# A change to a kernel

A Trainium2 kernel in Tile for eight cores. Each change is traced through the code before it is run; then its result is given, and at the end why.

## The inputs

From the reference program:

~~~python
D_MODEL = 1024
BATCH = 1
SEQ = 512
DEPTH = 2
GRID_W = 64
CTX_LEN = 256
HG_WIDTH = D_MODEL // 2
HG_HEADS = HG_WIDTH // 128
HG_DK = HG_WIDTH // HG_HEADS
HG_DV = HG_DK
ML_WIDTH = D_MODEL - HG_WIDTH
ML_HEADS = 4
ML_DK = ML_WIDTH // ML_HEADS // 2
ML_DV = ML_WIDTH // ML_HEADS
ML_CONV = 3
MIX_WIDTH = HG_WIDTH + ML_WIDTH
PROJ_DIM = 5 * HG_WIDTH + 2 * ML_HEADS * ML_DK + 2 * ML_WIDTH + 4 * ML_HEADS
CHUNK = 64
D_FF = 2816
N_EXPERTS = 8
TOP_K = 2
D_EXPERT = D_FF // TOP_K
DEEPNORM_ALPHA = (2 * DEPTH) ** 0.25
DEEPNORM_BETA = (8 * DEPTH) ** -0.25
LN_EPS = 1e-5
RMS_EPS = 1e-6
kernel_name = "hgrn2_mlstm_hybrid_dit_moe"
_drawn_inputs = setup_float32
def setup_float32(seed: int = 0) -> dict:
    key = jax.random.key(0)
    ks = jax.random.split(key, 24)
    nrm = jax.random.normal
    f32 = jnp.float32
    n_dense = (DEPTH + 1) // 2
    n_moe = DEPTH // 2
    d_in = D_MODEL ** -0.5
    ig_b = 0.1 * nrm(ks[10], (DEPTH, 2, 1, ML_HEADS), f32)
    fg_b = jnp.linspace(3.0, 6.0, ML_HEADS, dtype=f32) + 0.1 * nrm(ks[11], (DEPTH, 2, 1, ML_HEADS), f32)
    return {
        "x": nrm(ks[0], (BATCH, SEQ, D_MODEL), f32),
        "c": nrm(ks[1], (BATCH, D_MODEL), f32),
        "ctx": nrm(ks[2], (BATCH, CTX_LEN, D_MODEL), f32),
        "c_ctx": nrm(ks[3], (D_MODEL,), f32),
        "w_ada": 0.5 * d_in * nrm(ks[4], (DEPTH, D_MODEL, 6 * D_MODEL), f32),
        "b_ada": 0.02 * nrm(ks[5], (DEPTH, 6 * D_MODEL), f32),
        "w_in": d_in * nrm(ks[6], (DEPTH, D_MODEL, PROJ_DIM), f32),
        "ml_conv_w": (ML_CONV ** -0.5) * nrm(ks[7], (DEPTH, ML_CONV, 2 * ML_HEADS * ML_DK), f32),
        "ml_conv_b": 0.02 * nrm(ks[8], (DEPTH, 2 * ML_HEADS * ML_DK), f32),
        "hg_lower_bound": 0.1 * nrm(ks[9], (DEPTH, 2, HG_WIDTH), f32),
        "ml_gate_bias": jnp.concatenate([ig_b, fg_b], axis=2),
        "hg_norm": 1.0 + 0.05 * nrm(ks[12], (DEPTH, HG_HEADS, HG_DV), f32),
        "ml_norm": 1.0 + 0.05 * nrm(ks[13], (DEPTH, ML_HEADS, ML_DV), f32),
        "w_out": DEEPNORM_BETA * (MIX_WIDTH ** -0.5) * nrm(ks[14], (DEPTH, MIX_WIDTH, D_MODEL), f32),
        "ln_g": 1.0 + 0.05 * nrm(ks[15], (DEPTH, 2, D_MODEL), f32),
        "ln_b": 0.02 * nrm(ks[16], (DEPTH, 2, D_MODEL), f32),
        "ffn_w_gate_up": d_in * nrm(ks[17], (n_dense, D_MODEL, 2 * D_FF), f32),
        "ffn_w_down": DEEPNORM_BETA * (D_FF ** -0.5) * nrm(ks[18], (n_dense, D_FF, D_MODEL), f32),
        "router_w": d_in * nrm(ks[19], (n_moe, D_MODEL, N_EXPERTS), f32),
        "router_b": 0.01 * nrm(ks[20], (n_moe, N_EXPERTS), f32),
        "moe_w_gate_up": d_in * nrm(ks[21], (n_moe, N_EXPERTS, D_MODEL, 2 * D_EXPERT), f32),
        "moe_w_down": DEEPNORM_BETA * (D_EXPERT ** -0.5) * nrm(ks[22], (n_moe, N_EXPERTS, D_EXPERT, D_MODEL), f32),
    }
def setup_float32(seed=0):
    import zlib
    import numpy as np
    out = dict(_drawn_inputs(seed))
    spreads = {}
    factors = {'ctx': 6.237,
     'c_ctx': 4.363,
     'b_ada': 4.366,
     'ml_conv_b': 8.0,
     'hg_lower_bound': 23.779,
     'hg_norm': 8.0,
     'ml_norm': 8.0,
     'router_b': 47.431}
    for name, (base, spread) in spreads.items():
        noise = np.random.default_rng([zlib.crc32(name.encode()), seed]).standard_normal(out[name].shape)
        drawn = base * np.exp(spread * noise) if base else spread * noise
        out[name] = __import__('jax').numpy.asarray(drawn.astype(out[name].dtype))
    for name, factor in factors.items():
        out[name] = (out[name] * factor).astype(out[name].dtype)
    return out
def setup_inputs():
    return {k: jnp.asarray(v).astype(jnp.bfloat16) for k, v in setup_float32(0).items()}
~~~

## The kernel

This version passes the check below. Parts that the changes do not touch are left out, as marked.

~~~python
import contextlib
import ml_dtypes
import numpy as np
import concourse.bass as bass
import concourse.tile as tile
from concourse import mybir
F32 = mybir.dt.float32
BF = mybir.dt.bfloat16
U8 = mybir.dt.uint8
ALU = mybir.AluOpType
AF = mybir.ActivationFunctionType
RG = [list(range(8))]
# ... lines 13 to 15 left out
T = 768
LN32 = float(np.log(32.0))
MASKED = (1, 2, 4, 8)
SCAN = (
    """
ms K K2 f:0 f:1 F pp:1 O z c:0 q:0 w:0 q:1 w:1 proj:2:0 l0:0 proj:2:1 l0:1 L0 w:2 O2:1 O2:0 v:0
L:1 p:0 v:1 cv:0 vc:0 c:1
# ... lines 23 to 32 stand in the diff
L:1 p:0 v:1 cv:0 vc:0 c:1
L:2 p:1 v:2 vc:1 cv:1 c:2
# ... lines 35 to 43 stand in the diff
    mybir.EngineType.PE,
    mybir.EngineType.Activation,
    mybir.EngineType.DVE,
    mybir.EngineType.Pool,
    mybir.EngineType.SP,
# ... lines 49 to 59 left out
def _consts(nc):
# ... lines 61 to 63 left out
    for nts in ((0, 1), (2, 3, 4, 5)):
        for ab in range(2):
            for nt in nts:
                for q in range(8):
                    own[part, 16 * nt + 8 * ab + (7 - q if ab else q)] = 1.0
# ... lines 69 to 80 left out
    for h in MASKED + DIRECT:
        same = (i[:, None] // (2 * h)) == (i[None, :] // (2 * h))
        jf = (i[:, None] % (2 * h)) < h
        isec = (i[None, :] % (2 * h)) >= h
        masks.append((same & jf & isec).astype(np.uint8))
# ... lines 86 to 106 left out
def kernel(tc, ins, outs):
# ... lines 108 to 117 left out
    with es:
        P1 = es.enter_context(tc.tile_pool(name="consts", bufs=1))
        W = es.enter_context(tc.tile_pool(name="weights", bufs=1))
        FW = es.enter_context(tc.tile_pool(name="ffnw", bufs=7))
        A = es.enter_context(tc.tile_pool(name="acts", bufs=1))
        PS = es.enter_context(tc.tile_pool(name="psum", bufs=1, space=bass.MemoryType.PSUM))
        def ps(name):
            return PS.tile([128, 512], F32, name=name, tag="ps", bufs=5)
        def lv(name):
            return PS.tile([128, 512], F32, name=name, tag="lv", bufs=3)
        V, S, G, TE, SP = nc.vector, nc.scalar, nc.gpsimd, nc.tensor, nc.sync
        def mm(out, lhsT, rhs, start, stop, **kw):
            TE.matmul(out=out, lhsT=lhsT, rhs=rhs, start=start, stop=stop, **kw)
        def gate(dst, src):
            G.tensor_copy(dst, src)
# ... lines 133 to 135 left out
        def busy(n, w, p=None):
            p = lv("busy") if p is None else p
            for _ in range(n):
                mm(p[:, 0:w], onesb[:], onesb[:, 0:1].to_broadcast([128, w]), True, True)
        def vcopy(o, i):
            V.tensor_copy(o, i)
        def scopy(o, i):
            S.activation(o, i, AF.Copy)
        def chunk(name):
            return FW.tile([128, 6144], BF, name=name, tag="ch")
        vrA = P1.tile([28, 128], BF, name="vrA")
        SP.dma_start(out=vrA[8:16, :], in_=ins["c_ctx"][:].rearrange("(k p) -> k p", p=128))
        S.dma_start(out=vrA[0:8, :], in_=ins["c"][0].rearrange("(k p) -> k p", p=128))
        fx = P1.tile([128, 2, 128], BF, name="fx")
        SP.dma_start(out=fx[:], in_=c_fixed[:, :, :])
        S.dma_start(out=vrA[16:28, :], in_=ins["b_ada"][:, :].rearrange("l (k p) -> (l k) p", p=128))
# ... lines 152 to 159 left out
        S.dma_start(out=pm4[:], in_=c_perm[bass.ds(d, 1), :, :, :].rearrange("o p x f -> (o p) x f"))
        perms, idb, ownp = (pm4[:, 0, :], pm4[:, 1, :]), fx[:, 0, :], fx[:, 1, :]
        vrB = P1.tile([90, 128], BF, name="vrB")
        G.dma_start(out=vrB[0:32, :], in_=ins["ln_g"][:, :, :].rearrange("l i (k p) -> (l i k) p", p=128))
        G.dma_start(out=vrB[32:64, :], in_=ins["ln_b"][:, :, :].rearrange("l i (k p) -> (l i k) p", p=128))
        G.dma_start(out=vrB[64:72, :], in_=ins["hg_norm"][:, :, :].rearrange("l h p -> (l h) p"))
        G.dma_start(out=vrB[72:80, :], in_=ins["ml_norm"][:, :, :].rearrange("l h p -> (l h) p"))
        G.dma_start(out=vrB[80:82, :], in_=ins["hg_lower_bound"][:, 0, :])
        cw = ins["ml_conv_w"][:, :, :].rearrange("l t (s c) -> (l t) s c", s=2)
        cb = ins["ml_conv_b"][:, :].rearrange("l (s c) -> l s c", s=2)
        G.dma_start(out=vrB[82:88, :].rearrange("r (s c) -> r s c", s=2), in_=cw[:, :, bass.ds(64 * h, 64)])
        G.dma_start(out=vrB[88:90, :].rearrange("r (s c) -> r s c", s=2), in_=cb[:, :, bass.ds(64 * h, 64)])
        ds2 = P1.tile([128, 2], F32, name="ds2")
        G.dma_start(out=ds2[:], in_=c_dsel[bass.ds(d, 1), :, :].rearrange("o p f -> (o p) f"))
# ... lines 174 to 177 left out
        def load_a(l, after=None):
# ... lines 179 to 184 left out
        def load_b(l, wA, wV, after=None):
# ... lines 186 to 199 left out
        def load_g(l, after=None):
            w = ins["w_in"][l].rearrange("(k p) n -> p k n", p=128)
            wG = W.tile([128, 8, 2, 512], BF, name=f"wG{l}", tag="wG")
            if after is not None:
                gate(wG[0:1, 0, 0, 0:1], after)
            SP.dma_start(out=wG[:, :, 0, :], in_=w[:, :, 2048:2560])
            SP.dma_start(out=wG[:, :, 1, :], in_=w[:, :, 3600:4112])
            return wG
        def load_o(l):
            wO = W.tile([128, 8, 1024], BF, name=f"wO{l}", tag="wG")
# ... lines 210 to 215 left out
        def load_ffn(c, after=None):
            ch = chunk("ffc")
# ... lines 218 to 230 left out
        def warm(func, src):
            dm = A.tile([1, 1], F32, name="dm", tag="dm", bufs=4)
            S.activation(dm[:], src, func, bias=epsc[0:1, 0:1], scale=0.0)
# ... lines 234 to 272 left out
        with tc.collective(replica_groups=RG, shared_outs=[malls[0][:]], sems=1) as cc:
            (recv,) = cc.sems
            inc = cc.remote_dma_broadcast_einops(malls[0][:], mrow0[:], remote_sem=recv, repeat="R p f -> S p R f")
            lwa = load_a(0, mrow0[0:1, 0:1])
            cc.wait_inc(recv, inc, acquire=[malls[0][:]])
        cf = P1.tile([128, 385], F32, name="cf")
        G.dma_start(out=cf[:], in_=c_f32[:, :])
        idf, upper, negm = cf[:, 0:128], cf[:, 128:256], cf[:, 256:384]
        mk = P1.tile([128, 6, 128], U8, name="mk")
        G.dma_start(out=mk[:], in_=c_mask[:, :, :])
# ... lines 283 to 285 left out
        for name, nt in (("ctx", 2), ("x", 4)):
# ... lines 287 to 292 left out
        wG = load_g(0)
# ... lines 294 to 311 left out
        vc = P1.tile([128, 90], F32, name="vc")
        rwf = P1.tile([128, 8, 8], F32, name="rwf")
# ... lines 314 to 327 left out
        def tap_consts():
            for l in range(2):
                c0, c2 = vc[:, 82 + 3 * l : 83 + 3 * l], vc[:, 84 + 3 * l : 85 + 3 * l]
# ... lines 331 to 345 left out
        def own_tokens():
            for half in range(2):
                pxo = ps("pxo")
                for k in range(4):
                    mm(pxo[:, 96 * k : 96 * k + 96], xo[:, 512 * half + 128 * k : 512 * half + 128 * k + 128], ownp[0:96, 0:96], True, True)
                V.tensor_copy(xrt[:, 4 * half : 4 * half + 4, :], pxo[:, 0:384].rearrange("p (k t) -> p k t", k=4))
# ... lines 352 to 357 left out
        def lncol(l, i):
            o = (l * 2 + i) * 8
            return vc[:, o : o + 8], vc[:, 32 + o : 40 + o]
        gpr = {}
        def fold(l, i, l2, m_shift, m_scale):
            g, b = lncol(l, i)
            t = P1.tile([128, 2, 2, 8], F32, name=f"gpr{l}{i}")
            G.tensor_tensor(
                t[:, :, 0, :], modc[l2][:, :, 8 * m_scale : 8 * m_scale + 8], g.unsqueeze(1).to_broadcast([128, 2, 8]), ALU.mult
            )
            G.tensor_tensor(
                t[:, :, 1, :], modc[l2][:, :, 8 * m_scale : 8 * m_scale + 8], b.unsqueeze(1).to_broadcast([128, 2, 8]), ALU.mult
# ... lines 370 to 372 left out
        def layer_norm(xr, pv, l, m, i, nctx, ntok):
# ... lines 374 to 376 left out
            pst = ps("pst")
            for half in range(2):
                k0, k1 = 4 * half, 4 * half + 4
                if nctx:
                    V.tensor_tensor(u[:, k0:k1, 0:nctx], pv[half][:, :, 0:nctx], mbc(l, 1, m, k0, k1, nctx), ALU.mult)
                V.tensor_tensor(
                    u[:, k0:k1, nctx:ntok], pv[half][:, :, nctx:ntok], mbc(l, 0, m, k0, k1, ntok - nctx), ALU.mult
                )
                uv = u[:, k0:k1, 0:ntok]
                V.scalar_tensor_tensor(uv, xr[:, k0:k1, 0:ntok], ALPHA, uv, ALU.mult, ALU.add)
                G.tensor_copy(ub[:, k0:k1, 0:ntok], uv)
                S.activation(us[:, k0:k1, 0:ntok], uv, AF.Square)
            for half in range(2):
                for c, src in ((0, ub), (1, us)):
                    for k in range(4 * half, 4 * half + 4):
# ... lines 392 to 399 left out
            if i == 0:
                busy(8, 512)
            st3 = A.tile([128, 3, 96], F32, name="st3", tag="st3")
            mu, rs, t0 = (st3[:, x, 0:ntok] for x in range(3))
            V.tensor_scalar_mul(mu, pst[:, 0:ntok], 1.0 / 1024)
# ... lines 405 to 417 stand in the diff
            return nt
        def modulated(nt, l, i, nctx, ntok, dt, tag):
            hm = A.tile([128, 8, 96], dt, name="hm", tag=tag)
            t = gpr[l, i]
            def cols(c, x, k0, k1, n):
                return t[:, c, x, k0:k1].unsqueeze(2).to_broadcast([128, k1 - k0, n])
            if nctx:
                tmc = A.tile([128, 8, 32], F32, name="tmc", tag="ktok")
                G.tensor_tensor(tmc[:], nt[:, :, 0:nctx], cols(1, 0, 0, 8, nctx), ALU.mult)
                G.tensor_tensor(hm[:, :, 0:nctx], tmc[:], cols(1, 1, 0, 8, nctx), ALU.add)
            nx = ntok - nctx
            tmp = A.tile([128, 5, 64], F32, name="hmt", tag="sq", bufs=2)
            V.tensor_tensor(tmp[:], nt[:, 0:5, nctx:ntok], cols(0, 0, 0, 5, nx), ALU.mult)
            V.tensor_tensor(hm[:, 0:5, nctx:ntok], tmp[:], cols(0, 1, 0, 5, nx), ALU.add)
            for k in range(5, 8):
                S.activation(
                    hm[:, k, nctx:ntok],
                    nt[:, k, nctx:ntok],
# ... lines 436 to 440 left out
        def affine(nt, l, i, ntok):
            x2 = A.tile([128, 8, 96], F32, name="x2", tag="xres", bufs=2)
            g, b = lncol(l, i)
            xv = x2[:, :, 0:ntok]
            G.tensor_tensor(xv, nt[:, :, 0:ntok], g.unsqueeze(2).to_broadcast([128, 8, ntok]), ALU.mult)
            G.tensor_tensor(xv, xv, b.unsqueeze(2).to_broadcast([128, 8, ntok]), ALU.add)
            return x2
        xg = None
        for l in range(2):
# ... lines 450 to 457 left out
            if l == 1:
                hT = A.tile([128, 8, T], BF, name="hT", tag="hT")
            sh = {}
            src = xg if l else xt
            for i in range(2):
                sh["p", 0, i] = ps("pj")
            ph = {}
            def turn(k, part):
                a, b = ((0, 2), (2, 6))[part]
                p = ph[k, part] = (ps if part else lv)("ph")
# ... lines 468 to 504 left out
            Qf, Kf, f1, sgq = (scr[:, 768 * x : 768 * x + 768] for x in range(4))
            QB = [A.tile([128, T], BF, name=f"QB{x}", tag=f"QB{x}") for x in range(2)]
            KB = [A.tile([128, T], BF, name=f"KB{x}", tag=f"KB{x}") for x in range(2)]
            at = A.tile([128, 6, 128], BF, name="at", tag="at")
# ... lines 509 to 513 left out
            ab, lf, cs, Bc, ac, nac, fl = (g6[:, x, :] for x in range(7))
# ... lines 515 to 526 left out
            c0 = 128 * lt0
            def clear():
# ... lines 529 to 536 left out
            def proj(j, i, part=None):
# ... lines 538 to 543 left out
            def proj_both(j):
                for i in range(2):
                    sh["p", j, i] = ps("pj")
# ... lines 547 to 552 left out
            def feat_f(i):
                a, b = seg(i)
                S.activation(sgq[:, a:b], sh["p", 0, i][:, 0 : b - a], AF.Tanh, scale=0.5)
                V.tensor_scalar(Kf[:, a:b], sgq[:, a:b], kfc[:, l, 0:1], kfc[:, l, 1:2], ALU.mult, ALU.add)
                V.tensor_scalar(f1[:, a:b], sgq[:, a:b], kfc[:, l, 2:3], kfc[:, l, 3:4], ALU.mult, ALU.add)
                S.activation(KB[0][:, a:b], Kf[:, a:b], AF.Copy)
            def feat_q(i):
                a, b = seg(i)
                p = sh["p", 1, i]
                sq = A.tile([128, 384], F32, name="sq", tag="sq", bufs=2)
                S.activation(sq[:], p[:, 0 : b - a], AF.Tanh, scale=0.5)
                V.scalar_tensor_tensor(Qf[:, a:b], sq[:], 1.0, p[:, 0 : b - a], ALU.add, ALU.mult)
                S.activation(QB[0][:, a:b], Qf[:, a:b], AF.Copy)
            def fprod():
                fts = [f1]
                for x in range(7):
                    nb = T >> (x + 1)
# ... lines 570 to 572 left out
                    fts.append(fn)
                sh["ft"] = fts
            def halves(t, hh, half, start):
                return t[:, start:T].rearrange("p (b two e) -> p b two e", two=2, e=hh)[:, :, half, :]
            def update(x):
                if x == 1:
                    V.tensor_tensor(Qf[:, c0:T], Qf[:, c0:T], f1[:, c0:T], ALU.mult)
                    return
                hh = 1 << (x - 2)
                nb = T // (2 * hh)
                fv = sh["ft"][x - 2][:, 0 : 2 * nb].rearrange("p (b two) -> p b two", two=2)
                s0 = c0 // (2 * hh)
                qv = halves(Qf, hh, 1, c0)
                V.tensor_tensor(qv, qv, fv[:, s0:, 0].unsqueeze(2).to_broadcast([128, nb - s0, hh]), ALU.mult)
                kv = halves(Kf, hh, 0, 0)
                G.tensor_tensor(kv, kv, fv[:, :, 1].unsqueeze(2).to_broadcast([128, nb, hh]), ALU.mult)
            def casts(x):
                if x == 0:
                    return
                qb, kb = QB[x % 2], KB[x % 2]
                if x == 1:
                    S.activation(qb[:, c0:T], Qf[:, c0:T], AF.Copy)
                elif x == 8:
                    S.activation(kb[:, 0:640], Kf[:, 0:640], AF.Copy)
# ... lines 597 to 605 stand in the diff
                if g < 2 - len(GO):
                    return
                n = g - (2 - len(GO))
                (ga, gb_), pl = GO[n], sh["pl", 0][n]
                for lt in range(ga, gb_):
                    o, t0 = 128 * (lt - ga), 128 * lt
                    mm(pl[:, o : o + 128], KB[0][:, t0 : t0 + 128], QB[0][:, t0 : t0 + 128], True, True)
            def first_rest():
                update(1)
                merge(0)
            def levelmm(x):
                hh = 1 << max(x - 1, 0)
                qb, kb = QB[x % 2], KB[0 if x == 1 else x % 2]
                direct = hh in DIRECT
                if not direct or hh == DIRECT[0]:
                    sh["pl", x] = [lv("pl") for _ in GO]
                tiles = sh["pl", 5 if direct else x]
                for (ga, gb_), pl in zip(GO, tiles):
                    for lt in range(ga, gb_):
                        o, t0 = 128 * (lt - ga), 128 * lt
                        if hh in DIRECT[1:]:
                            for b in range(0, 128, 2 * hh):
                                mm(
                                    pl[b : b + hh, o + b + hh : o + b + 2 * hh],
                                    kb[:, t0 + b : t0 + b + hh],
                                    qb[:, t0 + b + hh : t0 + b + 2 * hh],
# ... lines 632 to 634 left out
                        else:
                            mm(pl[:, o : o + 128], kb[:, t0 : t0 + 128], qb[:, t0 : t0 + 128], True, True)
            def merge(x):
                for (ga, gb_), pl in zip(GO, sh["pl", x]):
                    n = gb_ - ga
                    V.copy_predicated(
                        at[:, ga:gb_, :],
                        mk[:, x, :].unsqueeze(1).to_broadcast([128, n, 128]),
                        pl[:, 0 : 128 * n].rearrange("p (n w) -> p n w", n=n),
                    )
            def level(x):
# ... lines 646 to 651 left out
            def gates_mm():
                pgz = ps("pgz")
# ... lines 654 to 657 left out
            def chain(x):
# ... lines 659 to 696 left out
            def logsig(x):
# ... lines 698 to 711 left out
            def chain_mm(x):
# ... lines 713 to 742 left out
            def maskrow(x):
# ... lines 744 to 751 left out
            def conv(i):
# ... lines 753 to 764 left out
            def conv_silu(i):
# ... lines 766 to 782 left out
            def kt(x):
# ... lines 784 to 788 left out
            def kv(x):
# ... lines 790 to 795 left out
            def stt(lt):
                st = sts[lt % 2]
# ... lines 798 to 819 left out
            def att_e(j):
                i0 = max(j, lt0) * 128
                wdt = T - i0
                if j < 2:
                    et = sh["et", j] = A.tile([128, T], F32, name="et", tag="et", bufs=2)
                else:
                    et = sh["et", j] = (sgq, zc[:, 0:512], zs[:, 0:384], zs[:, 384:768])[j - 2]
# ... lines 827 to 842 left out
                    V.tensor_tensor(mt[:, a:b], psj[:, 0 : b - a], sh["et", j][:, a:b], ALU.mult)
# ... lines 844 to 854 left out
            def att_n(x):
# ... lines 856 to 858 left out
                dn = A.tile([128, 2, 3], F32, name="dn", tag="dn", bufs=2)
                V.scalar_tensor_tensor(dn[:, 0, 0:n], pov[:, :, 128], -1.0, fl[:, ga:gb_], ALU.mult, ALU.max)
                V.tensor_tensor(dn[:, 0, 0:n], dn[:, 0, 0:n], pov[:, :, 128], ALU.max)
                V.reciprocal(dn[:, 1, 0:n], dn[:, 0, 0:n])
                V.tensor_tensor(
                    otok[:, ga:gb_, :], pov[:, :, 0:128], dn[:, 1, 0:n].unsqueeze(2).to_broadcast([128, n, 128]), ALU.mult
                )
                pt = sh["pt", x] = ps("pt")
                for i in range(ga, gb_):
                    mm(pt[:, 128 * (i - ga) : 128 * (i - ga) + 128], otok[:, i, :], idb, True, True)
            def att_ship(x):
                ship(sh["pt", x], 1, *GM[x], (scopy, vcopy))
            def og(y, part):
                if part == 0:
                    sh["pg", y] = ps("pg")
                pgv = sh["pg", y][:, 0:384].rearrange("p (m t) -> p m t", m=4)[:, :, 0:ntok]
                for m in (2 * part, 2 * part + 1):
                    for k in range(8):
                        mm(pgv[:, m, :], wG[:, k, y, 128 * m : 128 * m + 128], ho[:, k, 0:ntok], k == 0, k == 7)
            def og_act(y):
                pgv = sh["pg", y][:, 0:384].rearrange("p (m t) -> p m t", m=4)[:, :, 0:ntok]
                gv = gt[:, 4 * y : 4 * y + 4, 0:ntok]
                nb_ = hnorm[:, 8 * y + 4 * l : 8 * y + 4 * l + 4].unsqueeze(2).to_broadcast([128, 4, ntok])
# ... lines 882 to 893 left out
            def own2(c):
                if l == 0:
                    own_mod(c)
            def consts():
                if l == 0:
                    column_consts()
            def taps():
                if l == 0:
                    tap_consts()
            def consts2():
                if l == 0:
# ... lines 905 to 911 stand in the diff
            for step in SCAN[l].split():
                name, *args = step.split(":")
                ops[name](*(int(x) for x in args))
            warm(AF.Sqrt, snd[0:1, 0, 0:1])
            wO = load_o(l)
            rcv = A.tile([128, 8, 2 * ntok], BF, name="rcv", tag="et", bufs=2)
            with tc.collective(replica_groups=RG, shared_outs=[rcv[:]], sems=1) as cc:
                (recv,) = cc.sems
                inc = cc.remote_dma_broadcast_einops(rcv[:], snd[:], remote_sem=recv, rearrange="R p S f -> S p R f")
                cc.wait_inc(recv, inc, acquire=[rcv[:]])
# ... lines 922 to 928 left out
            for y in range(2):
                for a in range(2):
                    eng = V
                    for s, e in ((0, 2), (2, 6)) if l == 0 else ((0, 4),):
                        eng.tensor_tensor(
# ... lines 934 to 936 left out
            prc = ps("prc")
            for y in range(2):
                m0, m1 = 4 * y, 4 * y + 4
                S.activation(ysq[:, m0:m1, 0:ntok], y32[:, m0:m1, 0:ntok], AF.Square)
                for m in range(m0, m1):
                    mm(prc[0:ntok, m : m + 1], ysq[:, m, 0:ntok], onesb[:, 0:1], True, True)
            yg = A.tile([128, 8, 96], F32, name="yg", tag="t3b")
# ... lines 944 to 949 stand in the diff
            V.reciprocal(rsc[0:ntok, :], rsc[0:ntok, :])
            V.tensor_copy(rsh[0:ntok, 0, :], rsc[0:ntok, :])
            V.tensor_tensor(rsh[0:ntok, 1, :], rsc[0:ntok, :], rsh[0:ntok, 0, :], ALU.subtract)
            yb = A.tile([128, 8, 96], BF, name="yb", tag="at")
            for y in range(2):
                m0, m1 = 4 * y, 4 * y + 4
                pr = ps("pr")
                prv = pr[:, 0:384].rearrange("p (m t) -> p m t", m=4)[:, :, 0:ntok]
                for m in range(4):
                    for x in range(2):
                        mm(
                            prv[:, m, :],
                            rsh[0:ntok, x, m0 + m : m0 + m + 1].to_broadcast([ntok, 128]),
                            idb[0:ntok, 0:ntok],
# ... lines 964 to 967 left out
            pxs = [ps("px") for _ in range(2)]
# ... lines 969 to 981 left out
            nt = layer_norm(xres, pxv, l, 2, 0, nctx, ntok)
            if l == 0:
                h2 = modulated(nt, 0, 0, nctx, ntok, BF, "ho")
                pfo = [ps("pfo") for _ in range(2)]
                pfv = [p[:, 0:384].rearrange("p (m t) -> p m t", m=4) for p in pfo]
                acts = {}
                def up(c):
# ... lines 989 to 995 left out
                    sl = A.tile([128, 2, 96], F32, name="sl", tag="sl", bufs=2)
                    S.activation(sl[:], pguv[:, 0], AF.Tanh, scale=0.5)
                    ac2 = A.tile([128, 2, 96], BF, name="ac2", tag="ac2", bufs=2)
# ... lines 999 to 1014 left out
                x1 = affine(nt, 0, 0, ntok)
                lwa = load_a(1, x1[0:1, 0, 0:1])
                load_b(1, *lwa)
                for c in range(1, 11):
                    up(c)
                    down(c - 1)
                    if c == 1:
                        mown1 = sh["mrow1"]
                        with tc.collective(replica_groups=RG, shared_outs=[malls[1][:]], sems=1) as cc:
                            (recv,) = cc.sems
                            inc = cc.remote_dma_broadcast_einops(
                                malls[1][:], mown1[:], remote_sem=recv, repeat="R p f -> S p R f"
                            )
                            cc.wait_inc(recv, inc, acquire=[malls[1][:]])
                    if c == 8:
                        mods_recv(1)
                        fold(0, 1, 1, 0, 1)
                        fold(1, 0, 1, 3, 4)
                warm(AF.Sqrt, acts[10][0:1, 0, 0:1])
                down(10)
                nt = layer_norm(x1[:], pfv, 0, 5, 1, nctx, ntok)
# ... lines 1036 to 1056 stand in the diff
                for c in range(6):
# ... lines 1058 to 1064 stand in the diff
                    SP.dma_start(out=gu[:, :, 1, 0:wdt], in_=msrc[:, :, 1408 + 256 * c : 1408 + 256 * c + wdt])
                    SP.dma_start(out=wd[:, 0 : wdt // 128, :], in_=mdsrc[:, 2 * c : 2 * c + wdt // 128, :])
                    moe.append((gu, wd))
            else:
                h4 = modulated(nt, 1, 0, 0, 64, F32, "gt")
# ... lines 1070 to 1084 stand in the diff
                V.max(t8[:], lg[:])
                nsum = A.tile([64, 1], F32, name="nsum", tag="nsum")
                V.scalar_tensor_tensor(nsum[:], t8[:, 0:1], -1.0, t8[:, 1:2], ALU.mult, ALU.subtract)
                V.tensor_scalar_mul(nsum[:], nsum[:], 0.5)
                cb_ = A.tile([64, 8], F32, name="cb_", tag="cb_")
# ... lines 1090 to 1096 left out
                hs = big[:, 4096:6144].rearrange("p (k n) -> p k n", k=8)
# ... lines 1098 to 1101 left out
                with tc.collective(replica_groups=RG, shared_outs=[hg_, cg[:]], sems=2) as cc:
                    r0, r1 = cc.sems
                    pat = dict(repeat="R (t p) f -> S (R p) t f", sizes={"t": 4, "p": 16})
                    i0 = cc.remote_dma_broadcast_einops(hg_[:, :, 0:512], hsend[:, 0:512], remote_sem=r0, **pat)
                    i1 = cc.remote_dma_broadcast_einops(cg[:], cb_[:], remote_sem=r1, **pat)
                    i0 += cc.remote_dma_broadcast_einops(hg_[:, :, 512:1024], hsend[:, 512:1024], remote_sem=r0, **pat)
                    cc.wait_inc(r1, i1, acquire=[cg[:]])
                    cc.wait_inc(r0, i0, acquire=[hg_])
                V.tensor_tensor(cg[:], cg[:], selt[:].unsqueeze(1).to_broadcast([128, 4, 8]), ALU.mult)
# ... lines 1111 to 1113 left out
                mskb = A.tile([128, 4], BF, name="mskb", tag="mskb")
                V.tensor_single_scalar(mskb[:], wtk, 0.0, ALU.is_gt)
                psl = ps("psl")
                mm(psl[:, 0:4], upb[:], mskb[:], True, False, skip_group_check=True)
                for t in range(3):
# ... lines 1119 to 1125 stand in the diff
                whl = A.tile([128, 2, 4], BF, name="whl", tag="whl")
# ... lines 1127 to 1132 stand in the diff
                    for t in range(4):
                        V.tensor_scalar(oh[:, t, :], iota[:, s0 : s0 + ns], slot[:, t : t + 1], 1.0, ALU.is_equal, ALU.mult)
                    for kk in range(4):
                        pg = lv("pgh")
                        for k in (2 * kk, 2 * kk + 1):
                            o = ns * (k % 2)
                            for t in range(4):
                                mm(pg[:, o : o + ns], hg_[:, t, 128 * k : 128 * k + 128], oh[:, t, :], t == 0, t == 3)
# ... lines 1141 to 1165 stand in the diff
                        c0 = 128 * (m % 2)
                        pg = lv("pgm")
                        for g in range(2):
                            for k in range(8):
                                mm(pg[:, ns * g : ns * g + ns], gu[:, k, g, c0 : c0 + 128], hs[:, k, 0:ns], k == 0, k == 7)
                        sl = A.tile([128, 256], F32, name="slm", tag="sq", bufs=2)
# ... lines 1172 to 1174 left out
                    def edown(m):
                        _, wd = moe[m // 2]
                        for st in range(nst):
                            for f in range(2):
                                if m == 0:
                                    pds_[st, f] = ps("pdn")
                                mm(
                                    pds_[st, f][:],
                                    actm[:, m, 128 * st : 128 * st + 128],
                                    wd[:, m % 2, 512 * f : 512 * f + 512],
                                    m == 0,
# ... lines 1186 to 1191 stand in the diff
                    edown(10)
                    for st in range(nst):
                        S.activation(ysl[:, st, 0:512], pds_[st, 0][:], AF.Copy, scale=wsl[:, st : st + 1])
                        V.tensor_scalar_mul(ysl[:, st, 512:1024], pds_[st, 1][:], wsl[:, st : st + 1])
                    for f in range(8):
                        pd = lv("pso")
                        for st in range(nst):
                            mm(pd[:], ysl[:, st, 128 * f : 128 * f + 128], oht[:, st, :], st == 0, st == nst - 1)
                        pdv = pd[:].rearrange("p (t r q) -> p r t q", t=4, r=8)
                        mv = moh[f // 4][:, :, f % 4, :].rearrange("p r (t q) -> p r t q", t=4)
                        if s0 == 0:
                            (scopy if f % 2 else vcopy)(mv, pdv)
                        else:
                            V.tensor_tensor(mv, mv, pdv, ALU.add)
                moe_block(0, 256)
                nsel = nc.values_load(cnt[0:1, 0:1], min_val=0, max_val=512)
                with tc.If(nsel > 256):
# ... lines 1209 to 1214 stand in the diff
                with tc.collective(replica_groups=RG, shared_outs=rsv, shared_ins=mov, sems=2) as cc:
                    inc = [
                        cc.remote_dma_broadcast_einops(
                            rsv[x], mov[x], remote_sem=cc.sems[x], reduce="R p (S e) -> S p e", op=ALU.add
# ... lines 1219 to 1221 left out
                    for x in range(2):
                        cc.wait_inc(cc.sems[x], inc[x], acquire=[rsv[x]], acquire_for_writing=[mov[x]])
                nt = layer_norm(x1[:], [rsum[:, 0:4, :], rsum[:, 4:8, :]], 1, 5, 1, 0, 64)
# ... lines 1225 to 1227 left out
                ntv = nt[:, :, 0:64].rearrange("p k (t a q) -> p k a t q", a=2, q=8)
                xsend = A.tile([64, 1024], BF, name="xsendf", tag="xo")
                xf = A.tile([128, 4, 1024], BF, name="xf", tag="hT")
                halves_ = [slice(0, 512), slice(512, 1024)]
                with tc.collective(replica_groups=RG, shared_outs=[xf[:]], sems=2) as cc:
                    incs = []
                    for half in range(2):
                        ptk = ps("ptkf")
                        for k in range(4 * half, 4 * half + 4):
# ... lines 1237 to 1239 left out
                        for k in range(4 * half, 4 * half + 4):
                            mm(ptk[0:64, 128 * (k % 4) : 128 * (k % 4) + 128], xb[:, k, :], idb, True, True)
                        fs = halves_[half]
                        (vcopy if half else scopy)(xsend[:, fs], ptk[0:64, :])
                        inc = 0
                        for a in range(2):
                            inc += cc.remote_dma_broadcast_einops(
                                xf[64 * a : 64 * a + 64, :, fs],
                                xsend[32 * a : 32 * a + 32, fs],
                                remote_sem=cc.sems[half],
                                repeat="R (t q) f -> S (R q) t f",
                                sizes={"t": 4, "q": 8},
                            )
                        incs.append(inc)
                    ov = out[0].rearrange("(t p) f -> p t f", p=128)
                    for half in range(2):
                        fs = halves_[half]
                        cc.wait_inc(cc.sems[half], incs[half], acquire=[xf[:, :, fs]])
                        SP.dma_start(out=ov[0:64, :, fs], in_=xf[0:64, :, fs])
                        for r, eng in enumerate((S, G, SP, S, G, SP, S, G)):
                            eng.dma_start(
                                out=ov[120 - 8 * r : 128 - 8 * r, :, fs], in_=xf[64 + 8 * r : 72 + 8 * r, :, fs]
                            )
~~~

## The check

Each version is built for the chip and then run in the instruction-level simulator with its race detector on. The run must end, and the outputs must be finite and agree with the reference within bounds. A version can fail by a data race, a semaphore race, a deadlock, NaN or inf, wrong values, a read of memory that it has not written, or a refusal by the build. The simulator fills memory that was never written with NaN and refuses most reads of bytes that still belong to an earlier tile. Tile gives a tile its slot at its first write; tiles of one tag take their slots in the order in which the code first writes them, while other ready work may be reordered; a deadlock over slots is found when the kernel is built.

## Change 1, to the kernel above

~~~diff
--- before.py
+++ after.py
@@ -23,10 +23,10 @@
 L:2 p:1 v:2 vc:1 cv:1 c:2
 L:3 p:2 v:3 vc:2 cs:0 c:3
 L:4 p:3 v:4 vc:3 cs:1 c:4
-L:5 p:4 k:0 v:5 vc:4 c:5 kc:0 K3
-L:6 k:1 vc:5 kc:1 mr:0 g:0:0 g:0:1 e:0
-L:7 g:1:0 s:0 mr:1 g:1:1 e:1 ga:0
-L:8 s:1 e:2 kt:0 kt:1 qc ga:1 s:2 kv:0 kv:1 st:0 st:1 e:3 hi:0 hi:1 s:3 st:2 e:4 o:0 st:3 s:4 e:5 st:4 s:5 hs:0 hs:1 n:0 hx:0 o:1 hx:1 n:1 x:0 x:1 M
+L:5 p:4 k:0 v:5 vc:4 c:5 kc:0
+L:6 k:1 vc:5 mr:0 kc:1 g:0:0 mr:1
+L:7 e:0 s:0 g:0:1 e:1 s:1
+L:8 e:2 g:1:0 s:2 kt:0 kt:1 qc e:3 g:1:1 kv:0 kv:1 st:0 st:1 s:3 e:4 hi:0 hi:1 st:2 st:3 s:4 e:5 st:4 o:0 s:5 hs:0 hs:1 o:1 hx:0 n:0 hx:1 n:1 x:0 x:1 M Z K3 ga:0 ga:1
 """,
     """
 ms f:0 f:1 F pp:1 z c:0 q:0 w:0 q:1 w:1 proj:2:0 l0:0 proj:2:1 l0:1 L0 w:2 v:0
@@ -35,9 +35,9 @@
 L:3 p:2 v:3 vc:2 cs:0 c:3
 L:4 p:3 v:4 vc:3 cs:1 c:4
 L:5 p:4 k:0 v:5 vc:4 c:5 kc:0
-L:6 k:1 vc:5 kc:1 mr:0 g:0:0 g:0:1 e:0
-L:7 g:1:0 s:0 mr:1 g:1:1 e:1 ga:0
-L:8 s:1 e:2 kt:0 kt:1 qc ga:1 s:2 kv:0 kv:1 st:0 st:1 e:3 hi:0 hi:1 s:3 st:2 e:4 o:0 st:3 s:4 e:5 st:4 s:5 hs:0 hs:1 n:0 hx:0 o:1 hx:1 n:1 x:0 x:1 M
+L:6 k:1 vc:5 mr:0 kc:1 g:0:0 mr:1
+L:7 e:0 s:0 g:0:1 e:1 s:1
+L:8 e:2 g:1:0 s:2 kt:0 kt:1 qc e:3 g:1:1 kv:0 kv:1 st:0 st:1 s:3 e:4 hi:0 hi:1 st:2 st:3 s:4 e:5 st:4 o:0 s:5 hs:0 hs:1 o:1 hx:0 n:0 hx:1 n:1 x:0 x:1 M Z K3 ga:0 ga:1
 """,
 )
 ORDERED = {
@@ -405,13 +405,20 @@
             V.tensor_tensor(t0, mu, mu, ALU.mult)
             V.scalar_tensor_tensor(t0, pst[:, 128 : 128 + ntok], 1.0 / 1024, t0, ALU.mult, ALU.subtract)
             S.activation(t0, t0, AF.Sqrt, bias=epsc[:, 0:1])
-            V.reciprocal(rs, t0)
             if (l, i) != (1, 1):
                 warm(AF.Tanh, t0[0:1, 0:1])
             nt = A.tile([128, 8, 96], F32, name="nt", tag="t3b")
-            for k0, k1, eng in ((0, 3, V), (3, 6, V), (6, 8, G)):
-                nv = nt[:, k0:k1, 0:ntok]
-                eng.tensor_tensor(nv, u[:, k0:k1, 0:ntok], mu.unsqueeze(1).to_broadcast([128, k1 - k0, ntok]), ALU.subtract)
+            def center(k0, k1, eng):
+                eng.tensor_tensor(
+                    nt[:, k0:k1, 0:ntok],
+                    u[:, k0:k1, 0:ntok],
+                    mu.unsqueeze(1).to_broadcast([128, k1 - k0, ntok]),
+                    ALU.subtract,
+                )
+            center(6, 8, G)
+            center(0, 3, V)
+            V.reciprocal(rs, t0)
+            center(3, 6, V)
             for k0, k1, eng in ((0, 3, V), (3, 6, V), (6, 8, G)):
                 nv = nt[:, k0:k1, 0:ntok]
                 eng.tensor_tensor(nv, nv, rs.unsqueeze(1).to_broadcast([128, k1 - k0, ntok]), ALU.mult)
@@ -597,9 +604,14 @@
                 else:
                     hh = 1 << (x - 1)
                     S.activation(halves(qb, hh, 1, c0), halves(Qf, hh, 1, c0), AF.Copy)
-                    S.activation(halves(kb, hh, 0, c0), halves(Kf, hh, 0, c0), AF.Copy)
+                    if x >= 6:
+                        G.tensor_copy(halves(kb, hh, 0, c0), halves(Kf, hh, 0, c0))
+                    else:
+                        S.activation(halves(kb, hh, 0, c0), halves(Kf, hh, 0, c0), AF.Copy)
             def qcast():
-                S.activation(QB[0][:, c0:T], Qf[:, c0:T], AF.Copy)
+                G.tensor_copy(QB[0][:, c0:T], Qf[:, c0:T])
+            def idle():
+                busy(6, 512)
             def first_mm(g):
                 if g == 0:
                     sh["pl", 0] = [lv("pl") for _ in GO]
@@ -905,7 +917,7 @@
                     late_consts()
                     fold(0, 0, 0, 3, 4)
             ops = dict(
-                proj=proj, f=feat_f, q=feat_q, F=fprod, L=level, z=gates_mm, ms=clear, c=chain, p=chain_mm, K=consts, K2=taps, K3=consts2, l0=first_mm, L0=first_rest, qc=qcast, O2=own2, w=logsig, pp=proj_both, mr=maskrow, cv=conv, cs=conv_silu,
+                proj=proj, f=feat_f, q=feat_q, F=fprod, L=level, z=gates_mm, ms=clear, c=chain, p=chain_mm, K=consts, K2=taps, K3=consts2, l0=first_mm, L0=first_rest, qc=qcast, Z=idle, O2=own2, w=logsig, pp=proj_both, mr=maskrow, cv=conv, cs=conv_silu,
                 k=kshift, kc=kshift_copy, v=vals, vc=vals_copy, kt=kt, kv=kv, st=stt, hi=hg_in, hs=hg_state, hx=hg_ship,
                 e=att_e, s=att_s, o=att_o, n=att_n, x=att_ship, g=og, ga=og_act, M=mods1, O=own,
             )
@@ -944,6 +956,7 @@
             for y in range(2):
                 m0, m1 = 4 * y, 4 * y + 4
                 V.tensor_tensor(yg[:, m0:m1, 0:ntok], y32[:, m0:m1, 0:ntok], gt[:, m0:m1, 0:ntok], ALU.mult)
+            busy(2, 512)
             rsc = A.tile([96, 8], F32, name="rsc", tag="rsc")
             rsh = A.tile([96, 2, 8], BF, name="rsh", tag="rsh")
             S.activation(rsc[0:ntok, :], prc[0:ntok, 0:8], AF.Sqrt, bias=epsc[0:ntok, 1:2], scale=1.0 / 128)
@@ -1036,21 +1049,30 @@
                 hb = modulated(nt, 0, 1, nctx, ntok, BF, "ho")
                 x2 = affine(nt, 0, 1, ntok)
                 xsend = A.tile([96, 1024], BF, name="xsend", tag="xo")
-                for half in range(2):
-                    ptk = ps("ptk")
-                    for k in range(4):
-                        mm(ptk[0:96, 128 * k : 128 * k + 128], hb[:, 4 * half + k, :], idb, True, True)
-                    (vcopy if half else scopy)(xsend[:, 512 * half : 512 * half + 512], ptk[0:96, :])
                 xg = A.tile([128, 6, 1024], BF, name="xg", tag="xt")
-                with tc.collective(replica_groups=RG, shared_outs=[xg[:]], sems=1) as cc:
-                    (recv,) = cc.sems
-                    inc = cc.remote_dma_broadcast_einops(
-                        xg[:], xsend[:], remote_sem=recv, repeat="R (t p) f -> S (R p) t f", sizes={"t": 6, "p": 16}
-                    )
-                    cc.wait_inc(recv, inc, acquire=[xg[:]])
+                with tc.collective(replica_groups=RG, shared_outs=[xg[:]], sems=2) as cc:
+                    incs = []
+                    for half in range(2):
+                        fs = slice(512 * half, 512 * half + 512)
+                        ptk = ps("ptk")
+                        for k in range(4):
+                            mm(ptk[0:96, 128 * k : 128 * k + 128], hb[:, 4 * half + k, :], idb, True, True)
+                        (vcopy if half else scopy)(xsend[:, fs], ptk[0:96, :])
+                        incs.append(
+                            cc.remote_dma_broadcast_einops(
+                                xg[:, :, fs],
+                                xsend[:, fs],
+                                remote_sem=cc.sems[half],
+                                repeat="R (t p) f -> S (R p) t f",
+                                sizes={"t": 6, "p": 16},
+                            )
+                        )
+                    for half in range(2):
+                        fs = slice(512 * half, 512 * half + 512)
+                        cc.wait_inc(cc.sems[half], incs[half], acquire=[xg[:, :, fs]])
                 ho = hb[:, :, 32:96]
                 xres = x2[:, :, 32:96]
-                wG = load_g(1, xg[0:1, 0, 0:1])
+                wG = load_g(1, xg[0:1, 0, 512:513])
                 moe = []
                 msrc = ins["moe_w_gate_up"][0, 0].rearrange("(k p) n -> p k n", p=128)
                 mdsrc = ins["moe_w_down"][0, 0].rearrange("(k p) n -> p k n", p=128)
@@ -1058,7 +1080,7 @@
                     wdt = 256 if c < 5 else 128
                     ch = chunk("moc")
                     if c == 0:
-                        gate(ch[0:1, 0:1], xg[0:1, 0, 0:1])
+                        gate(ch[0:1, 0:1], xg[0:1, 0, 512:513])
                     gu = ch[:, 0:4096].rearrange("p (k g n) -> p k g n", k=8, g=2)
                     wd = ch[:, 4096:6144].rearrange("p (k n) -> p k n", k=2)
                     SP.dma_start(out=gu[:, :, 0, 0:wdt], in_=msrc[:, :, 256 * c : 256 * c + wdt])
@@ -1070,15 +1092,15 @@
                 x1 = affine(nt, 1, 0, 64)
                 h4b = A.tile([128, 8, 64], BF, name="h4b", tag="ho")
                 V.tensor_copy(h4b[:], h4[:, :, 0:64])
+                plg = ps("plg")
+                for k in range(8):
+                    mm(plg[0:64, 0:8], h4[:, k, 0:64], rwf[:, k, :], k == 0, k == 7)
                 hsend = A.tile([64, 1024], BF, name="hsend", tag="xo")
                 for half in range(2):
                     ptk = ps("ptkm")
                     for k in range(4):
                         mm(ptk[0:64, 128 * k : 128 * k + 128], h4b[:, 4 * half + k, :], idb, True, True)
-                    (vcopy if half else scopy)(hsend[:, 512 * half : 512 * half + 512], ptk[0:64, :])
-                plg = ps("plg")
-                for k in range(8):
-                    mm(plg[0:64, 0:8], h4[:, k, 0:64], rwf[:, k, :], k == 0, k == 7)
+                    scopy(hsend[:, 512 * half : 512 * half + 512], ptk[0:64, :])
                 lg = A.tile([64, 8], F32, name="lg", tag="lg")
                 V.tensor_tensor(lg[:], plg[0:64, 0:8], rb[0:64, :], ALU.add)
                 t8 = A.tile([64, 8], F32, name="t8", tag="t8")
@@ -1119,7 +1141,7 @@
                     mm(psl[:, t + 1 : 4], onesb[:], mskb[:, t : t + 1].to_broadcast([128, 3 - t]), False, t == 2, skip_group_check=True)
                 for t in range(4):
                     mm(psl[:, 4:5], onesb[:], mskb[:, t : t + 1], False, t == 3, skip_group_check=True)
-                busy(7, 512)
+                busy(3, 512)
                 V.tensor_tensor(slot, psl[:, 0:4], mskb[:], ALU.mult)
                 cnt = A.tile([1, 1], mybir.dt.int32, name="cnt", tag="cnt")
                 V.tensor_copy(cnt[:], psl[0:1, 4:5])
@@ -1127,6 +1149,7 @@
                 V.tensor_copy(whl[:, 0, :], wtk)
                 V.tensor_tensor(whl[:, 1, :], wtk, whl[:, 0, :], ALU.subtract)
                 moh = [W.tile([128, 8, 4, 64], BF, name="mo", tag=t_) for t_ in ("wG", "wA")]
+                wsl_ = []
                 def moe_block(s0, ns):
                     nst = ns // 128
                     oh = A.tile([128, 4, ns], BF, name="oh", tag="et", bufs=2)
@@ -1141,25 +1164,6 @@
                         (scopy if kk % 2 else vcopy)(
                             hs[:, 2 * kk : 2 * kk + 2, 0:ns], pg[:, 0 : 2 * ns].rearrange("p (k n) -> p k n", k=2)
                         )
-                    oht = A.tile([128, 2, 512], BF, name="oht", tag="et", bufs=2)
-                    pw = ps("pw")
-                    for st in range(nst):
-                        for t in range(4):
-                            for x in range(2):
-                                mm(
-                                    pw[:, st : st + 1],
-                                    oh[:, t, 128 * st : 128 * st + 128],
-                                    whl[:, x, t : t + 1],
-                                    t == 0 and x == 0,
-                                    t == 3 and x == 1,
-                                )
-                    wsl = A.tile([128, 2], F32, name="wsl", tag="wsl")
-                    V.tensor_copy(wsl[:, 0:nst], pw[:, 0:nst])
-                    for st in range(nst):
-                        pt = ps("pot")
-                        for t in range(4):
-                            mm(pt[:, 128 * t : 128 * t + 128], oh[:, t, 128 * st : 128 * st + 128], idb, True, True)
-                        scopy(oht[:, st, :], pt[:])
                     pds_ = {}
                     def eup(m):
                         gu, _ = moe[m // 2]
@@ -1186,6 +1190,26 @@
                                     m == 10,
                                 )
                     eup(0)
+                    oht = A.tile([128, 2, 512], BF, name="oht", tag="et", bufs=2)
+                    pw = ps("pw")
+                    for st in range(nst):
+                        for t in range(4):
+                            for x in range(2):
+                                mm(
+                                    pw[:, st : st + 1],
+                                    oh[:, t, 128 * st : 128 * st + 128],
+                                    whl[:, x, t : t + 1],
+                                    t == 0 and x == 0,
+                                    t == 3 and x == 1,
+                                )
+                    wsl = A.tile([128, 2], F32, name="wsl", tag="wsl")
+                    wsl_.append(wsl)
+                    V.tensor_copy(wsl[:, 0:nst], pw[:, 0:nst])
+                    for st in range(nst):
+                        pt = ps("pot")
+                        for t in range(4):
+                            mm(pt[:, 128 * t : 128 * t + 128], oh[:, t, 128 * st : 128 * st + 128], idb, True, True)
+                        scopy(oht[:, st, :], pt[:])
                     for m in range(1, 11):
                         eup(m)
                         edown(m - 1)
@@ -1209,6 +1233,7 @@
                     moe_block(256, 128)
                     with tc.If(nsel > 384):
                         moe_block(384, 128)
+                warm(AF.Sqrt, wsl_[0][0:1, 0:1])
                 rsum = A.tile([128, 8, 64], BF, name="rsum", tag="at")
                 rsv = [rsum[:, 4 * x : 4 * x + 4, :].rearrange("p k t -> p (k t)") for x in range(2)]
                 mov = [m_[:].rearrange("p r k t -> p (r k t)") for m_ in moh]
~~~

### Trace

1. Hunks in order.
- Both SCAN strings: K3 goes from `L:5` to the end; `ga:0 ga:1` go to the end; `g`, `mr`, `e`, `s`, `o`, `n`, `hx` are permuted; `Z` is new.
- `layer_norm`: `V.reciprocal(rs, t0)` moves between centering operations; `nt` keeps tag `t3b`.
- `casts`: for x of 6 and 7, `kb` is cast on GpSimd. `qcast` also goes to GpSimd. `idle` runs six matmuls into an `lv` tile.
- `busy(2, 512)` is added after `yg`.
- The `xg` exchange is split into halves with two semaphores; two gates read column 512.
- `plg` goes before `ptkm`; both `hsend` copies go to ScalarE.
- `busy(7, 512)` becomes `busy(3, 512)`.
- `moe_block`: `oht`, `pw` and `wsl` go after `eup(0)`; each `wsl` is appended to `wsl_`.
- After the `If`, `warm(AF.Sqrt, wsl_[0][0:1, 0:1])` is added.

2. Does `og_act` read a constant before K3 makes it? It reads `hnorm`. The new tail is `M Z K3 ga:0 ga:1`, so K3 is written first in code order for l = 0. For l = 1 the constants already exist. Whether another step between old and new K3 reads something from `late_consts` cannot be seen, since that body is left out. `fold(0, 0, 0, 3, 4)` writes `gpr[0, 0]`, first read by `modulated(nt, 0, 0, ...)` after the scan. That printed reader is safe.

3. Do delayed `ga` steps exhaust the five `ps` slots? `og(0, 0)` creates one `pg`, `og(1, 0)` another; both stay live to `ga`, leaving three. At the tail, `n:0` creates `pt` 0 and `n:1` creates `pt` 1, released by `x:0` and `x:1`. With two `pg` and two `pt` there are four banks, and K3 or M has one even before the ships finish. `o:0` and `o:1` now precede `n:0`; if each `pov` is a `ps` tile, the two `pg` and two `pov` make four, the fifth serves `pt` 0, and the read of `pov` 0 frees one for `pt` 1. The bodies of `kv`, `hi`, `hs` and `att_o` are left out, so their simultaneous banks cannot be totalled. No printed cycle arises: `ga` needs only `pg` and constants, and no printed attention step needs `gt`.

4. `layer_norm`, by indices: GpSimd centers 6:8, VectorE centers 0:3, then reciprocal, then 3:6. Each of the eight k indices is centered once. The multiplying loop still follows and reads `rs` after its reciprocal. `t0` is written by Sqrt and read by both warm and reciprocal; nothing overwrites it between. Tile's access tracking supplies the cross-engine waits.

5. Are the new GpSimd operands legal? `Qf` and `Kf` are slices of `scr`; `QB` and `KB` are SBUF tiles from pool `A`. Neither copy uses PSUM, which the Trainium skill's PSUM page forbids to GpSimd. For x = 6, hh = 32; for x = 7, hh = 64; the destination and source halves have equal shape. x = 8 takes its unchanged `elif`. The copies go from F32 to BF, as `G.tensor_copy(ub..., uv)` does in `layer_norm`. `qc` in `L:8` overwrites `QB[0]` after the level matmuls that read it in code order, a tracked dependence.

6. `busy`: `p = lv("busy")` is a full [128, 512] F32 bank, each matmul starts and stops, and w = 512 fits the bank. Nothing reads the result. Six or two matmuls on TensorE into one tile stay in program order, and no other engine touches that tile, so no cross-engine collision appears.

7. Split exchange. Half 0 writes `xsend[:, 0:512]` with ScalarE, sends to `xg[:, :, 0:512]` on `cc.sems[0]`; half 1 uses columns 512:1024 and `cc.sems[1]`. Each wait takes `incs[half]` on its own semaphore and acquires the same columns. No increment can meet the other wait. `load_g(1, xg[0:1, 0, 512:513])` and the chunk gate read bytes acquired by the second wait. The 96 source rows remain t = 6 by p = 16. Nothing is left unwritten.

8. `plg` earlier: it reads `h4` and `rwf`, both already written. The two `ptkm` copies put PSUM into SBUF on ScalarE, which is allowed. The reduced busy count changes no data.

9. `moe_block(0, 256)`: nst = 2. The `et` order stays `oh`, then `oht`. `eup(0)` reads `hs` and `gu`, not `oht`, `pw` or `wsl`. `ps` order is `pw`, `pot`, `pot`, then four `pdn` in `edown(0)`; the first three are consumed by copies, leaving room for four. `wsl` is written before the scaling after `edown(10)`, and `oht` before the `pso` matmuls. The move itself holds.

10. The list `wsl_`: how many slots does `wsl` have? `A` is opened with `bufs=1`, and `wsl = A.tile([128, 2], F32, name="wsl", tag="wsl")` passes no bufs. One slot. Block 0 appends tile W0 and writes it. Block 1, inside `with tc.If(nsel > 256):`, calls `moe_block(256, 128)`, which creates W1 under the same tag; its first write is `V.tensor_copy(wsl[:, 0:nst], pw[:, 0:nst])`. The nested block creates W2.

11. When is W0 free? Before the change its last readers were block 0's two scalings, ahead of the `If`. Now `warm(AF.Sqrt, wsl_[0][0:1, 0:1])` is a reader of W0, and it is placed after the `If`. A tile's release depends on all its accessors. Hence W1's write waits for the release, the release waits for warm, and warm follows the block containing W1's write.

12. Could warm be issued before the `If` and break the cycle? Its data are ready early: W0, `epsc`, and a `dm` tile with four slots. Ready work may be reordered, but an `If` is scheduled as a discrete unit whose contents do not interleave with outside work. Once that unit is entered, warm cannot run inside it. Only hoisting warm ahead of the whole unit would save the build, and no printed line asks for that. The value of nsel does not matter, since the slot conflict is met while building both branches.

13. Weighing: the exchange, the reorderings and the GpSimd casts hold on the printed lines; PSUM pressure from late `ga` is partly unseen. The gravest fault is W0 kept alive across an `If` that needs its only slot. The forecast is a slot deadlock found at build, with doubt left for a scheduler that hoists warm ahead of the `If`.

Verdict before the run: it deadlocks (chance of passing: 36 in 100).

### Result

The version deadlocked.

~~~text
concourse.bass_interp.DeadlockException: Deadlock detected!
Tile wsl_3450 (needed by I-3373, BassTileConditionalBlock from kernel.py::1232) is waiting for a slot of tag 'wsl' (without tag= or offset=, a tile's tag is its name) of pool 'acts' (bufs=1); all of that tag's slots are held by wsl_3051.
If the tiles on a line above must be live at the same time, raise bufs= for their tag or give some of them another tag.
Core 0, ins I-4064, InstActivation from kernel.py::233 deadlocked waiting for instruction I-3373, BassTileConditionalBlock from kernel.py::1232 to start in instruction I-4064
Core 0, ins I-4066, InstRemoteDMABroadcastHostgenTriggerAnt from kernel.py::1240 deadlocked waiting for instruction I-4059, InstTensorTensor from kernel.py::1229 to complete in instruction I-4066
Core 0, ins I-4066, InstRemoteDMABroadcastHostgenTriggerAnt from kernel.py::1240 deadlocked waiting for instruction I-3702, InstTensorTensor from kernel.py::1229 to complete in instruction I-4066
Core 0, ins I-4066, InstRemoteDMABroadcastHostgenTriggerAnt from kernel.py::1240 deadlocked waiting for
~~~

## Trying a fix

Steps 10 to 12 found it: `wsl_3051` is W0, `wsl_3450` is W1 in I-3373, the `If`, and I-4064 is the late `warm`. Its source must need no slot inside the `If`; `moh[0]` qualifies and takes no space, unlike a larger `bufs`.

~~~diff
--- before.py
+++ after.py
@@ -1150,5 +1150,4 @@
                 V.tensor_tensor(whl[:, 1, :], wtk, whl[:, 0, :], ALU.subtract)
                 moh = [W.tile([128, 8, 4, 64], BF, name="mo", tag=t_) for t_ in ("wG", "wA")]
-                wsl_ = []
                 def moe_block(s0, ns):
                     nst = ns // 128
@@ -1204,5 +1203,4 @@
                                 )
                     wsl = A.tile([128, 2], F32, name="wsl", tag="wsl")
-                    wsl_.append(wsl)
                     V.tensor_copy(wsl[:, 0:nst], pw[:, 0:nst])
                     for st in range(nst):
@@ -1234,5 +1232,5 @@
                     with tc.If(nsel > 384):
                         moe_block(384, 128)
-                warm(AF.Sqrt, wsl_[0][0:1, 0:1])
+                warm(AF.Sqrt, moh[0][0:1, 0, 0, 0:1])
                 rsum = A.tile([128, 8, 64], BF, name="rsum", tag="at")
                 rsv = [rsum[:, 4 * x : 4 * x + 4, :].rearrange("p k t -> p (k t)") for x in range(2)]
~~~

W0 again ends with its two scalings before the `If`, so W1 and W2 can take the one slot in turn. `moh[0]` is allocated once and its element is written at f = 0 in block 0, hence never unwritten. The warm only adds a read beside the exchange's reads, and scale 0.0 keeps Sqrt's input at the bias. What remains is a fault elsewhere in this large change that the deadlock hid, such as the split exchange or the late `ga` steps. Chance of passing: 85 in 100.

The patched version passed the check.

The run confirms that moving the read off `wsl` ends the deadlock; a larger `bufs` was not run, nor was the patched version on a chip. The patch cures the fault. It gives up the early-ready source: `warm` now waits for the last write of its `moh[0]` element, and the last in code order lies in the nested `If`. "its two scalings" are two lines, hence four instructions at nst = 2. The other hunks passed together; none is proven alone.

## Why change 1 failed

The rule is that a tile keeps its slot until all its accessors are done, and that an `If` is scheduled as one unit; the message shows that the read was not hoisted ahead of it. Before the change, the last readers of block 0's `wsl` were its scalings, ahead of the `If`, so one slot served the blocks in turn.

On a chip. The build stops while the instructions are being ordered, so no program exists and nothing reaches a chip.

The trace in hindsight. Steps 10 and 11 decided it. Two side statements are false, and neither touches the verdict. Step 1 says that `K3` goes from `L:5` to the end in both strings, but the second string had no `K3` before and only gains one, which does nothing for l = 1. Step 11 counts two scalings, but its two lines run once per `st`, so with nst = 2 there are four.

Step 12 left open whether `warm` could go ahead of the unit; the message settles that it did not. Steps 2 and 3 rested partly on left-out bodies: `late_consts`, and the bank use of `kv`, `hi`, `hs` and `att_o`. The patched version keeps the new scan order and passes, so both doubts end there for the check.

To carry over. When a change reads a tile after an `If`, check whether a block inside that `If` first writes another tile of the same tag, and count the tag's slots against the tiles kept alive by the late read.
